# DeltaNet head preparation: k and q share one paired tile, with a fused Gram product and a shorter prep schedule

A Trainium2 kernel in Tile, reviewed for correctness before it was run.

## The reference

~~~python
import jax, jax.numpy as jnp
from jax import lax
import numpy as np
D_MODEL = 1024
BATCH = 1
SEQ = 1024
DEPTH = 2
N_MIXERS = 2
N_A_LAYERS = (DEPTH + 1) // 2
N_B_LAYERS = DEPTH // 2
DN_HEADS = 8
DN_HEAD_DIM = 128
DN_KEY = DN_HEADS * DN_HEAD_DIM
DN_VAL = DN_HEADS * DN_HEAD_DIM
DN_QKV = 2 * DN_KEY + DN_VAL
DN_IN = DN_QKV + DN_VAL + 2 * DN_HEADS
DN_CONV = 4
DN_CHUNK = 64
CF_CH = D_MODEL
CF_KERNEL = 31
FF_DIM = 4 * D_MODEL
ALPHA = (2.0 * DEPTH) ** 0.25
BETA_INIT = (8.0 * DEPTH) ** -0.25
N_MOD = 6
LN_EPS = 1e-5
RMS_EPS = 1e-6
L2_EPS = 1e-6
kernel_name = "hybrid_gdn_conformer_deepnorm_adaln"
def layer_norm(x, g, b):
    xf = x.astype(jnp.float32)
    mu = jnp.mean(xf, axis=-1, keepdims=True)
    var = jnp.mean(jnp.square(xf - mu), axis=-1, keepdims=True)
    return ((xf - mu) * lax.rsqrt(var + LN_EPS) * g + b).astype(x.dtype)
def l2_normalize(x):
    xf = x.astype(jnp.float32)
    return xf * lax.rsqrt(jnp.sum(xf * xf, axis=-1, keepdims=True) + L2_EPS)
def causal_depthwise_conv(x, w):
    k, ch = w.shape
    return lax.conv_general_dilated(
        x, w.astype(x.dtype)[:, None, :], window_strides=(1,), padding=((k - 1, 0),),
        dimension_numbers=('NWC', 'WIO', 'NWC'), feature_group_count=ch)
def gated_delta_rule(q, k, v, g, beta):
    b, s, h, dk = q.shape
    dv = v.shape[-1]
    c = DN_CHUNK
    n = s // c
    f32 = jnp.float32
    def chunks(t):
        t = t.astype(f32).reshape((b, n, c, h) + t.shape[3:])
        return jnp.moveaxis(t, 3, 1)
    q, k, v, g, beta = chunks(q), chunks(k), chunks(v), chunks(g), chunks(beta)
    q = q * (dk ** -0.5)
    gam = jnp.cumsum(g, axis=-1)
    causal = jnp.tril(jnp.ones((c, c), dtype=bool))
    strict = jnp.tril(jnp.ones((c, c), dtype=bool), -1)
    diff = gam[..., :, None] - gam[..., None, :]
    decay = jnp.exp(jnp.where(causal, diff, -jnp.inf))
    kb = k * beta[..., None]
    a_kk = jnp.where(strict, jnp.einsum('bhncd,bhnsd->bhncs', kb, k) * decay, 0.0)
    eye = jnp.eye(c, dtype=f32)
    t_inv = lax.linalg.triangular_solve(eye + a_kk, jnp.broadcast_to(eye, a_kk.shape),
                                        left_side=True, lower=True)
    u = jnp.matmul(t_inv, v * beta[..., None])
    w = jnp.matmul(t_inv, kb * jnp.exp(gam)[..., None])
    a_qk = jnp.einsum('bhncd,bhnsd->bhncs', q, k) * decay
    q_dec = q * jnp.exp(gam)[..., None]
    k_dec = k * jnp.exp(gam[..., -1:] - gam)[..., None]
    g_last = jnp.exp(gam[..., -1])
    def step(state, xs):
        u_i, w_i, a_i, qd_i, kd_i, gl_i = xs
        v_new = u_i - jnp.einsum('bhck,bhkv->bhcv', w_i, state)
        o_i = (jnp.einsum('bhck,bhkv->bhcv', qd_i, state)
               + jnp.einsum('bhcs,bhsv->bhcv', a_i, v_new))
        state = state * gl_i[..., None, None] + jnp.einsum('bhck,bhcv->bhkv', kd_i, v_new)
        return state, o_i
    xs = tuple(jnp.moveaxis(t, 2, 0) for t in (u, w, a_qk, q_dec, k_dec, g_last))
    s0 = jnp.zeros((b, h, dk, dv), f32)
    _, o = lax.scan(step, s0, xs)
    return jnp.transpose(o, (1, 0, 3, 2, 4)).reshape(b, s, h, dv)
def deltanet_mixer(h, w_in, conv_w, a_log, dt_bias, norm_w, w_out):
    b, s, _ = h.shape
    proj = h @ w_in
    qkv, z, bt, at = jnp.split(proj, [DN_QKV, DN_QKV + DN_VAL, DN_QKV + DN_VAL + DN_HEADS], axis=-1)
    qkv = jax.nn.silu(causal_depthwise_conv(qkv, conv_w))
    q, k, v = jnp.split(qkv, [DN_KEY, 2 * DN_KEY], axis=-1)
    q = l2_normalize(q.reshape(b, s, DN_HEADS, DN_HEAD_DIM))
    k = l2_normalize(k.reshape(b, s, DN_HEADS, DN_HEAD_DIM))
    v = v.reshape(b, s, DN_HEADS, DN_HEAD_DIM)
    beta = jax.nn.sigmoid(bt.astype(jnp.float32))
    g = -jnp.exp(a_log.astype(jnp.float32)) * jax.nn.softplus(at.astype(jnp.float32) + dt_bias)
    o = gated_delta_rule(q, k, v, g, beta)
    o = o * lax.rsqrt(jnp.mean(o * o, axis=-1, keepdims=True) + RMS_EPS) * norm_w
    o = o * jax.nn.silu(z.reshape(b, s, DN_HEADS, DN_HEAD_DIM).astype(jnp.float32))
    return o.reshape(b, s, DN_VAL).astype(h.dtype) @ w_out
def conformer_conv_mixer(h, w_in, dw_w, dw_b, ln_g, ln_b, w_out):
    val, gate = jnp.split(h @ w_in, 2, axis=-1)
    u = val * jax.nn.sigmoid(gate)
    u = causal_depthwise_conv(u, dw_w) + dw_b
    u = jax.nn.silu(layer_norm(u, ln_g, ln_b))
    return u @ w_out
def sq_relu_mlp(h, w1, w2):
    return jnp.square(jax.nn.relu(h @ w1)) @ w2
def setup_inputs(seed: int = 0) -> dict:
    key = jax.random.key(seed)
    ks = jax.random.split(key, 24)
    nrm = jax.random.normal
    f32 = jnp.float32
    x = nrm(ks[0], (BATCH, SEQ, D_MODEL), f32)
    c = nrm(ks[1], (BATCH, D_MODEL), f32)
    ada_w = nrm(ks[2], (DEPTH, D_MODEL, N_MOD * D_MODEL), f32) * (0.1 * D_MODEL ** -0.5)
    ada_b = nrm(ks[3], (DEPTH, N_MOD * D_MODEL), f32) * 0.01
    ln_g = 1.0 + 0.01 * nrm(ks[4], (DEPTH, 2, D_MODEL), f32)
    ln_b = 0.01 * nrm(ks[5], (DEPTH, 2, D_MODEL), f32)
    dn_w_in = nrm(ks[6], (N_A_LAYERS, D_MODEL, DN_IN), f32) * D_MODEL ** -0.5
    dn_conv_w = nrm(ks[7], (N_A_LAYERS, DN_CONV, DN_QKV), f32) * DN_CONV ** -0.5
    dn_a_log = jnp.log(jax.random.uniform(ks[8], (N_A_LAYERS, DN_HEADS), f32, 1.0, 16.0))
    dt = jnp.exp(jax.random.uniform(ks[9], (N_A_LAYERS, DN_HEADS), f32, float(np.log(1e-3)), float(np.log(1e-1))))
    dn_dt_bias = dt + jnp.log(-jnp.expm1(-dt))
    dn_norm_w = 1.0 + 0.01 * nrm(ks[10], (N_A_LAYERS, DN_HEAD_DIM), f32)
    dn_w_out = nrm(ks[11], (N_A_LAYERS, DN_VAL, D_MODEL), f32) * (BETA_INIT * DN_VAL ** -0.5)
    cf_w_in = nrm(ks[12], (N_B_LAYERS, D_MODEL, 2 * CF_CH), f32) * D_MODEL ** -0.5
    cf_dw_w = nrm(ks[13], (N_B_LAYERS, CF_KERNEL, CF_CH), f32) * CF_KERNEL ** -0.5
    cf_dw_b = 0.01 * nrm(ks[14], (N_B_LAYERS, CF_CH), f32)
    cf_ln_g = 1.0 + 0.01 * nrm(ks[15], (N_B_LAYERS, CF_CH), f32)
    cf_ln_b = 0.01 * nrm(ks[16], (N_B_LAYERS, CF_CH), f32)
    cf_w_out = nrm(ks[17], (N_B_LAYERS, CF_CH, D_MODEL), f32) * (BETA_INIT * CF_CH ** -0.5)
    ff_w1 = nrm(ks[18], (DEPTH, D_MODEL, FF_DIM), f32) * D_MODEL ** -0.5
    ff_w2 = nrm(ks[19], (DEPTH, FF_DIM, D_MODEL), f32) * (BETA_INIT * FF_DIM ** -0.5)
    return {"x": x, "c": c, "ada_w": ada_w, "ada_b": ada_b, "ln_g": ln_g, "ln_b": ln_b,
            "dn_w_in": dn_w_in, "dn_conv_w": dn_conv_w, "dn_a_log": dn_a_log,
            "dn_dt_bias": dn_dt_bias, "dn_norm_w": dn_norm_w, "dn_w_out": dn_w_out,
            "cf_w_in": cf_w_in, "cf_dw_w": cf_dw_w, "cf_dw_b": cf_dw_b, "cf_ln_g": cf_ln_g,
            "cf_ln_b": cf_ln_b, "cf_w_out": cf_w_out, "ff_w1": ff_w1, "ff_w2": ff_w2}
def reference(x, c, ada_w, ada_b, ln_g, ln_b, dn_w_in, dn_conv_w, dn_a_log, dn_dt_bias,
              dn_norm_w, dn_w_out, cf_w_in, cf_dw_w, cf_dw_b, cf_ln_g, cf_ln_b, cf_w_out,
              ff_w1, ff_w2):
    cond = jax.nn.silu(c)
    for i in range(DEPTH):
        mod = cond @ ada_w[i] + ada_b[i]
        sh1, sc1, gt1, sh2, sc2, gt2 = [m[:, None, :] for m in jnp.split(mod, N_MOD, axis=-1)]
        h = x * (1.0 + sc1) + sh1
        j = i // N_MIXERS
        if i % N_MIXERS == 0:
            y = deltanet_mixer(h, dn_w_in[j], dn_conv_w[j], dn_a_log[j], dn_dt_bias[j],
                               dn_norm_w[j], dn_w_out[j])
        else:
            y = conformer_conv_mixer(h, cf_w_in[j], cf_dw_w[j], cf_dw_b[j], cf_ln_g[j],
                                     cf_ln_b[j], cf_w_out[j])
        x = layer_norm(ALPHA * x + (1.0 + gt1) * y, ln_g[i, 0], ln_b[i, 0])
        h = x * (1.0 + sc2) + sh2
        x = layer_norm(ALPHA * x + (1.0 + gt2) * sq_relu_mlp(h, ff_w1[i], ff_w2[i]), ln_g[i, 1], ln_b[i, 1])
    return x
_drawn_inputs = setup_inputs
def setup_inputs(seed=0):
    import zlib
    import numpy as np
    out = dict(_drawn_inputs(seed))
    spreads = {}
    factors = {'ada_b': 4.273,
     'ln_g': 2.77,
     'dn_norm_w': 36.327,
     'cf_dw_b': 8.0,
     'cf_ln_g': 64.0,
     'cf_ln_b': 64.0,
     'ln_b': 6.63}
    for name, (base, spread) in spreads.items():
        noise = np.random.default_rng([zlib.crc32(name.encode()), seed]).standard_normal(out[name].shape)
        drawn = base * np.exp(spread * noise) if base else spread * noise
        out[name] = __import__('jax').numpy.asarray(drawn.astype(out[name].dtype))
    for name, factor in factors.items():
        out[name] = (out[name] * factor).astype(out[name].dtype)
    return out
~~~

## The kernel before

This version passed the check below.

Parts that the change does not touch are left out, as marked.

~~~python
from contextlib import ExitStack
import numpy as np
import concourse.bass as bass
import concourse.tile as tile
from concourse import mybir
from concourse._compat import with_exitstack
F32 = mybir.dt.float32
F32R = mybir.dt.float32r
AF = mybir.ActivationFunctionType
ALU = mybir.AluOpType
PSUM = bass.MemoryType.PSUM
DRAM = bass.MemoryType.DRAM
P = 128
D = 1024
S = 1024
KT = D // P
HALF = 512
NH = 8
NCH = S // P
NC2 = NCH // 2
CONV = 4
CFK = 31
ALPHA = 4.0 ** 0.25
LN_EPS = 1e-5
RMS_EPS = 1e-6
L2_EPS = 1e-6
NB = 16
TL = 4
TS = 1
UB = 4
W_HI = 0.4696
W_LO = 0.6631
CONV_AT = (0.04, 0.0952, 0.1701, 0.2145, 0.3287)
PREP_AT = (-0.0922, -0.0063, 0.0109, 0.0442, 0.1551, 0.1822, 0.2501, 0.4031, 0.7425, 0.7828, 0.8401, 0.9083, 1.542)
DECAY_AT = (0.6769, 0.9619, 1.1256)
SUB_AT = 0.298
INV_AT = (
    0.0574, 0.2093, 0.25, 0.3372, 0.3589, 0.4297, 0.4435, 0.5718, 0.5945, 0.6543, 0.6832, 0.7381, 0.759, 0.7958,
    0.8358, 0.9055, 0.9108,
)
SCAN_AT = (
    -0.063, 0.0438, 0.0646, 0.0737, 0.1923, 0.1957, 0.2624, 0.275, 0.3428, 0.3708, 0.4601, 0.5212, 0.5543,
    0.5599, 0.6235, 0.6467, 0.679, 0.6933, 0.7165, 0.7298, 0.7456, 0.7805, 0.8816, 0.8984,
)
OUT_AT = (0.2955, 0.4211, 0.5883, 0.6113)
Z_AT = 0.076
DNO_AT = 0.0843
OG_AT = 4.8655
LATE_AT = (18.6148, 20.1732)
G0_AT = (-1.8177, -1.2288, -0.9117, -0.897, -0.6826, 0.1901, 0.5393, 0.6095, 0.7137)
FIRST_AT = (
    (-1.6342, -1.402, -1.3873, -1.1607, -0.4242), (-1.4535, -1.0235, -0.7953, -0.7828, -0.7674), (-0.9557, -0.7,
    -0.6574, -0.6087, -0.4834), (-0.8506, -0.606, -0.4536, -0.3976, -0.3709), (-0.6438, -0.3957, -0.3245,
    -0.2865, 0.6422), (-0.4803, -0.2705, -0.0426, 0.116, 0.2239), (-0.1979, 0.1019, 0.225, 0.6354, 0.7399),
)
W_FIRST = ((-1.2498, -0.7983, -0.4996),)
H0_AT = (0.8992, 1.98, 2.4218, 2.6956, 3.874, 4.2736, 6.2935, 6.8047)
G1_AT = (-0.0095, 0.088, 0.1601, 0.2135, 0.3241, 0.487, 0.7341, 0.7578, 1.2185, 1.3557)
PLAN = {
    0: (3, 0, ()), 1: (1, 4, ()), 2: (1, 2, ()), 3: (0, 2, ()), 4: (3, 0, ()), 5: (3, 0, ()), 7: (4, 0, ()), 8:
    (4, 0, ()), 14: (2, 1, ()), 15: (2, 1, ()), 16: (0, 2, ()), 17: (0, 2, (3,)), 18: (0, 0, (6, 0, 4, 7, 1)),
}
EACH = ((8, 5, 0, 0, 8, 5, 3, 9), (0, 0, 0, 0, 2, 15, 12, 7))
COVER = (11, 17, 9)
W_LEAD = (3.0597, 1.4266, 1.2767)
ADA_DENSE = 38
ADA_AT = (-0.869, 0.4221)
UP_AT = (0.2023, 0.2482, 0.2618, 0.3053)
RES_AT = (0.009,)
CF_AT = (0.0578, 0.4814, 0.1517)
TAP = (0.2267, 0.255)
LN = {
    'ln00_0': (0.077, 0.6353, 3.0871, 4.463, 0.3766), 'ln00_1': (0.6338, 0.3126, 3.008, 3.9046, 0.446),
    'ln01_0': (0.4583, 0.4111, 3.2284, 4.2898, 0.3693), 'ln01_1': (0.7274, 0.4273, 3.0443, 4.3616, 0.3873),
    'lncf0': (0.4636, 0.2638, 3.5923, 4.2059, 0.3626), 'lncf1': (0.2138, 0.6109, 3.1126, 4.2226, 0.4417),
    'ln10_0': (0.3567, 0.5683, 3.1074, 4.1425, 0.3701), 'ln10_1': (0.2831, 0.3342, 2.6848, 3.9202, 0.4583),
}
TOK_AT = (0.0336, 0.0339, 0.0617, 0.4138)
ROWS_AT = (-0.2768, -0.2717)
BACK_AT = (-0.1782, 0.0453, 0.5048, 0.7384, 0.8678, 0.9365)
LAST_AT = (
# ... lines 82 to 84 left out
FIN_AT = (
# ... lines 86 to 88 left out
C_ADAB = 0
C_LNG = C_ADAB + 96
C_LNB = C_LNG + 32
C_CONV = C_LNB + 32
C_NORM = C_CONV + 96
C_DW = C_NORM + 1
C_DWB = C_DW + 8 * CFK
C_CG = C_DWB + 8
C_CB = C_CG + 8
NCOLS = C_CB + 8
K_TRI = 0
K_STR = 1
K_LOW = 2
NCONST = 3
CONSTW = P + NCONST * P + NB * NB + 8
@with_exitstack
def tile_hybrid(ctx, tc, xT, c, adaT, cols, rows, gates, w_gate, w_first, w_dn, w_dno, w_cf, w_cfo,
                w_1, w_2, consts, out):
    nc = tc.nc
    ve, sc, te, gp = nc.vector, nc.scalar, nc.tensor, nc.gpsimd
    uid = [0]
    def nm(s):
        uid[0] += 1
        return f"{s}_{uid[0]}"
    class Bufs:
        def __init__(self, name, **tags):
            self.stack = ExitStack()
            self.pool, self.tags = self.stack.enter_context(tc.tile_pool(name=name, bufs=1)), tags
        def __call__(self, tag, n=HALF, dt=F32, p=P):
            return self.pool.tile([p, n] if isinstance(n, int) else [p] + n, dt, name=nm(tag), tag=tag,
                                  bufs=self.tags.get(tag, 1))
        def close(self):
            self.stack.close()
    hb = Bufs("act", tz=3, lo=20)
    wb = Bufs("weights", raw=3, whi=2, wlo=2)
    cb = Bufs("const")
    sm = Bufs("small", st=2, mv=2, lnst=2, lnrow=2, rs=2, nb=2, ssk=2, ssq=2, nk=2, br2=6, eq=6, gl=6, ss=3)
    sm("pad", 96)
    dr = ctx.enter_context(tc.tile_pool(name="dr", bufs=1, space=DRAM))
    pstack = ExitStack()
    banks = {}
    def psum_phase(**tags):
        pstack.close()
        banks["pool"] = pstack.enter_context(tc.tile_pool(name=nm("psum"), bufs=1, space=PSUM))
        banks.update(tags)
    def bank(tag):
        return banks["pool"].tile([P, HALF], F32, name=nm(tag), tag=tag, bufs=banks[tag])
    psum_phase(pd=2, pp=2, pi=2, ps=2)
    def blk(j):
        return slice(j * P, (j + 1) * P)
    def half_of(hf):
        return slice(hf * HALF, (hf + 1) * HALF)
    count = {}
    def did(*key):
# ... lines 143 to 147 left out
    def raw_tile(ap):
        raw = wb("raw", 1024)
        nc.sync.dma_start(raw, ap)
        return raw
    def ada(l, j, k, raw=None):
        if raw is None:
            raw = raw_tile(adaT[l, j * KT + k])
        else:
            nc.sync.dma_start(raw, adaT[l, j * KT + k])
        ada_sum(raw, l, j, k)
    def ada_sum(raw, l, j, k):
        did("ada", l, j)
        ve.tensor_tensor_reduce(out=raw, in0=raw, in1=condb, op0=ALU.mult, op1=ALU.add,
                                scale=1.0, scalar=0.0, accum_out=mod[l][j][:, k:k + 1])
        a = C_ADAB + l * 48 + j * KT + k
        m = mod[l][j][:, k:k + 1]
        ve.scalar_tensor_tensor(m, m, 1.0 if j in (1, 2, 4, 5) else 0.0, col[:, a:a + 1], op0=ALU.add, op1=ALU.add)
    ada_left = [(l, j, k) for l, j in ((0, 2), (0, 3), (0, 4), (0, 5), (1, 0), (1, 1), (1, 2), (1, 3), (1, 4), (1, 5))
                for k in range(KT)]
# ... lines 167 to 169 left out
    def load_w(ap):
# ... lines 171 to 174 left out
        ve.tensor_tensor(lo, raw, hi.bitcast(F32), op=ALU.subtract)
        return hi, lo
    def mm3(ps, w, off, acts, first=True, last=True):
        n = len(acts)
        for i, (ah, al) in enumerate(acts):
            s_ = slice(off + i * P, off + (i + 1) * P)
            te.matmul(ps, lhsT=w[0][:, s_], rhs=ah, start=(first and i == 0), stop=False)
            te.matmul(ps, lhsT=w[0][:, s_], rhs=al, start=False, stop=False)
            te.matmul(ps, lhsT=w[1][:, s_], rhs=ah, start=False, stop=(last and i == n - 1))
    H = [[None] * KT, [None] * KT]
    AX = [[None] * KT, [None] * KT]
    def ax_tile(k, hf):
        return hb(f"ax{k}_{hf}")
    def lo_of(lo, x32, hi):
        ve.tensor_tensor(lo, x32, hi.bitcast(F32), op=ALU.subtract)
# ... lines 190 to 194 left out
    def power(o, i, e):
        gp.tensor_tensor(o, i, expo[e][:, 0:i.shape[1]], op=ALU.pow)
    def resid(ps, k, hf, g):
        ve.scalar_tensor_tensor(AX[hf][k], ps, g[:, k:k + 1], AX[hf][k], op0=ALU.mult, op1=ALU.add)
    def x_again(k, hf):
        AX[hf][k] = ax_tile(k, hf)
        nc.sync.dma_start(AX[hf][k], xT[k][:, half_of(hf)])
        gp.tensor_scalar(AX[hf][k], AX[hf][k], ALPHA, None, op0=ALU.mult)
    nc.sync.dma_start(condb, c.broadcast_to([P, D]))
    sc.activation(condb, condb, AF.Silu)
    col = cb("col", NCOLS)
    nc.sync.dma_start(col, cols)
    def h0(k, hf, b=None):
        b = b or hb
        t = b("tz")
        nc.sync.dma_start(t, xT[k][:, half_of(hf)])
        s_, b_ = mod[0][1][:, k:k + 1], mod[0][0][:, k:k + 1]
        x32 = b("tz")
        sc.activation(x32, t, AF.Identity, bias=b_, scale=s_)
        put_h(k, hf, lambda hi: sc.activation(hi, t, AF.Identity, bias=b_, scale=s_), x32)
    sb = Bufs("start", raw=6, tz=6)
    first = [bank(t) for t in ("pd", "pd", "pp", "pp", "pi", "pi", "ps", "ps")]
    for k in range(KT):
        ada(0, 0, k, sb("raw", D))
        ada(0, 1, k, sb("raw", D))
        h0(k, 0, sb)
        w = load_w(w_first[k])
        for n, ps in enumerate(first):
            mm3(ps, w, n * P, [H[0][k]], k == 0, k == KT - 1)
    sb.close()
    ident = cb("ident", P)
    nc.sync.dma_start(ident, consts[:, 0:P])
    dp = Bufs("dnp")
    kcl = dp("kcl", CONSTW - P)
    nc.sync.dma_start(kcl, consts[:, P:])
    kc = kcl[:, 0:NCONST * P].rearrange("p (n m) -> p n m", m=P)
    low16 = kc[:, K_LOW, :]
    eye = kcl[:, NCONST * P:NCONST * P + NB * NB]
    blk_mask = kcl[:, NCONST * P + NB * NB:]
    gate_c = cb("gate_c", [2, NH])
    nc.sync.dma_start(gate_c, gates.rearrange("(o a) h -> o a h", o=1).broadcast_to([P, 2, NH]))
    expo = {}
    for e in (0.5, -0.5):
        expo[e] = cb(nm("expo"), NC2)
        gp.memset(expo[e], e)
    db = Bufs("dn", pre=2, k=4, q=4, v=2, NT=2, A=2, Xc=2, o=2, gb=2, Rt=2, vt=2)
    VC = [P, NC2, P]
    GS = [P, NH, NC2]
    future = dp("future", P)
    ve.tensor_scalar(future, kc[:, K_TRI, :], -1.0, 1.0e30, op0=ALU.add, op1=ALU.mult)
    nea = dp("nea", NH)
    sc.activation(nea, gate_c[:, 0, :], AF.Exp)
    ve.tensor_scalar(nea, nea, -1.0, None, op0=ALU.mult)
    hist = dp("hist", [24, CONV - 1])
    gp.memset(hist, 0.0)
    states = [dp(f"S{h}", P) for h in range(NH)]
    beta, gam, negam, kdec, gdr = {}, {}, {}, {}, {}
    def v3(t):
        return t.rearrange("p (c m) -> p c m", m=P)
    def bc_col(t2d):
        return t2d.unsqueeze(2).broadcast_to(VC)
    def flat(t):
        return t.rearrange("p h c -> p (h c)")
    def token_gates(hf):
        if hf == 0:
            ps = first[0]
        else:
            ps = yield
        gt = hb("tz")
        sc.copy(gt[0:16, :], ps[0:16, :])
        yield
        gps = bank("pp")
        for j in range(NC2):
            te.transpose(gps[:, j * 16:(j + 1) * 16], gt[0:16, blk(j)], ident[0:16, 0:16])
        yield
        gv = gps[:, 0:64].rearrange("p (c t h) -> p t h c", t=2, h=NH)
        def tile_(name):
            return dp(f"{name}{hf}", [NH, NC2])
        b_, gx, gy, gz, gq, gcol = [tile_(n) for n in ("beta", "gx", "gy", "gz", "gq", "gcol")]
        sc.activation(b_, gv[:, 0], AF.Sigmoid)
        ve.tensor_tensor(gx, gv[:, 1], gate_c[:, 1, :].unsqueeze(2).broadcast_to(GS), op=ALU.add)
        yield
        sc.activation(gy, gx, AF.Abs)
        sc.activation(gy, gy, AF.Exp, scale=-1.0)
        yield
        gp.tensor_scalar(gz, gy, 2.0, None, op0=ALU.add)
        yield
        ve.reciprocal(gz, gz)
        gp.tensor_mul(gy, gy, gz)
        gp.tensor_mul(gz, gy, gy)
        gp.tensor_scalar(gq, gz, 2.0 / 19.0, 2.0 / 17.0, op0=ALU.mult, op1=ALU.add)
# ... lines 286 to 293 left out
        n = NH * NC2
        ps = bank("pp")
        te.matmul(ps[:, 0:n], lhsT=kc[:, K_TRI, :], rhs=flat(gcol), start=True, stop=True)
        te.matmul(ps[:, n:2 * n], lhsT=kc[:, K_STR, :], rhs=flat(gcol), start=True, stop=True)
        yield
        gm, ng, kd = [tile_(x) for x in ("gam", "negam", "kdec")]
        ve.tensor_copy(flat(gm), ps[:, 0:n])
        sc.activation(flat(kd), ps[:, n:2 * n], AF.Exp)
        sc.activation(ng, gm, AF.Exp)
        yield
        ve.tensor_scalar(ng, ng, -1.0, None, op0=ALU.mult)
        ps = bank("pp")
        te.transpose(ps[0:n, 0:P], flat(gm), ident)
        yield
        grow = dp("grow", P, p=n)
        ve.tensor_copy(grow, ps[0:n, 0:P])
        d = dr.tile([NH, HALF], F32, name=nm("gdr"))
        nc.sync.dma_start(d.rearrange("h (c p) -> (h c) p", p=P), grow)
        beta[hf], gam[hf], negam[hf], kdec[hf], gdr[hf] = b_, gm, ng, kd, d
        yield
    def split_w(ap, d, b=wb):
        raw = raw_tile(ap)
        yield
        hi = b("whi", 1024, F32R)
        sc.copy(hi, raw)
        yield
        lo = b("wlo", 1024, F32R)
        ve.tensor_tensor(lo, raw, hi.bitcast(F32), op=ALU.subtract)
        d["w"] = (hi, lo)
        yield
    def dense_mm(d, hf, v):
        ps = bank("pd")
        for j in range(KT):
            assert count.get(("h", hf, j), 0) == v
            mm3(ps, d["w"], j * P, [H[hf][j]], j == 0, j == KT - 1)
            if j == KT - 1:
                d["ps"] = ps
            yield
    def conv(d, nt, hf, tag, out):
        ps = d["ps"]
        pre = db("pre", HALF + CONV - 1)
        gp.tensor_copy(pre[:, 0:CONV - 1], hist[:, nt, :])
        sc.copy(pre[:, CONV - 1:], ps)
        if hf == 0:
            gp.tensor_copy(hist[:, nt, :], pre[:, HALF:])
        a = db(tag)
        b_ = C_CONV + nt * CONV
        sc.activation(a, ps, AF.Copy, scale=col[:, b_ + 3:b_ + 4])
        yield
        for j in range(3):
            ve.scalar_tensor_tensor(a, pre[:, j:j + HALF], col[:, b_ + j:b_ + j + 1], a,
                                    op0=ALU.mult, op1=ALU.add)
            yield
        sc.activation(a, a, AF.Silu)
        out[tag] = a
        yield
    def z_out(d, h, hf):
        AX[hf][h] = ax_tile(h, hf)
        sc.activation(AX[hf][h], d["ps"], AF.Silu)
        yield
    def dno_out(d, k, hf):
        need("ada", 0, 2, n=KT)
        resid(d["ps"], k, hf, mod[0][2])
        yield
    def temp(kind, u):
        i = {"V": u % 2, "kd": 2 + u % 3, "E": 5 + u % 3}[kind]
        return hb(f"ax{i}_{1 if u < 10 else 0}")
    def head_decay(u, d):
        hf, h = divmod(u, NH)
        gb = db("gb")
        nc.sync.dma_start(gb, gdr[hf][h:h + 1, :].broadcast_to([P, HALF]))
        yield
        E = temp("E", u)
        for j in range(NC2):
            ve.scalar_tensor_tensor(E[:, blk(j)], gb[:, blk(j)], gam[hf][:, h, j:j + 1], future,
                                    op0=ALU.subtract, op1=ALU.min)
        yield
        sc.activation(E, E, AF.Exp)
        sc.activation(gb, gb, AF.Exp)
        gl = d["gl"] = sm("gl", NC2)
        gp.tensor_copy(gl, v3(gb)[:, :, P - 1])
        d["E"], d["gb"] = E, gb
        yield
    def head_prep(u, d):
        hf, h = divmod(u, NH)
        k = d["k"]
        kd = temp("kd", u)
        ssk, ssq = sm("ssk", NC2), sm("ssq", NC2)
        ps = bank("pp")
        for j in range(NC2):
            te.transpose(ps[:, blk(j)], k[:, blk(j)], ident)
        yield
        for j in range(NC2):
            sc.activation(kd[:, blk(j)], ps[:, blk(j)], AF.Square, accum_out=ssk[:, j:j + 1])
        gp.tensor_scalar(ssk, ssk, L2_EPS, None, op0=ALU.add)
        yield
        g = bank("pp")
        for j in range(NC2):
            te.matmul(g[:, blk(j)], lhsT=k[:, blk(j)], rhs=k[:, blk(j)], start=True, stop=True)
        yield
        nk = sm("nk", NC2)
        power(nk, ssk, 0.5)
        br2 = d["br2"] = sm("br2", NC2)
        ve.reciprocal(br2, ssk)
        ve.tensor_mul(br2, br2, beta[hf][:, h, :])
        yield
        NT = d["NT"] = db("NT")
        for j in range(NC2):
            ve.scalar_tensor_tensor(NT[:, blk(j)], g[:, blk(j)], br2[:, j:j + 1], d["E"][:, blk(j)],
                                    op0=ALU.mult, op1=ALU.mult)
        pitch = 8 * (NB * P + NB)
        d_in = dr.tile([NC2, pitch], F32, name=nm("d_in"), tag="d_in", bufs=2)
        nc.sync.dma_start(bass.AP(d_in.tensor, d_in.offset, [[P, P], [pitch, NC2], [1, P]]), v3(NT))
        A = d["A"] = db("A", [NB, NB], p=32)
        nc.sync.dma_start(A, bass.AP(d_in.tensor, d_in.offset, [[NB * P + NB, 32], [P, NB], [1, NB]]))
        yield
        for j in range(NC2):
            sc.activation(kd[:, blk(j)], ps[:, blk(j)], AF.Copy, scale=kdec[hf][:, h, j:j + 1])
        d["kd"] = kd
        yield
        ps = bank("pp")
        for j in range(NC2):
            te.transpose(ps[:, blk(j)], d["q"][:, blk(j)], ident)
        yield
        for j in range(NC2):
            sc.activation(ps[:, blk(j)], ps[:, blk(j)], AF.Square, accum_out=ssq[:, j:j + 1])
        gp.tensor_scalar(ssq, ssq, L2_EPS, None, op0=ALU.add)
        yield
        vn = hb("lo")
        ps = bank("pp")
        for j in range(NC2):
            te.transpose(ps[:, blk(j)], d["v"][:, blk(j)], ident)
        yield
        ve.tensor_tensor(v3(vn), v3(ps), bc_col(nk), op=ALU.mult)
        d["vn"] = vn
        eq = d["eq"] = sm("eq", NC2)
        ve.tensor_scalar(eq, ssq, RMS_EPS * P, None, op0=ALU.mult)
        yield
        g = bank("pp")
        for j in range(NC2):
            te.matmul(g[:, blk(j)], lhsT=k[:, blk(j)], rhs=d["q"][:, blk(j)], start=True, stop=True)
        yield
        ve.tensor_tensor(d["E"], g, d["E"], op=ALU.mult)
        d["kq"] = d["E"]
        yield
        ve.tensor_tensor(d["q"], d["q"], d["gb"], op=ALU.mult)
        d["qs"] = d["q"]
        yield
    def head_sub(u, d):
        A, XX, T = d["A"], db("X", [2, NB, NB], p=32), db("T", [NB, NB], p=32)
        X = XX[:, 0]
        gp.tensor_copy(X, eye[0:32].rearrange("p (a b) -> p a b", a=NB))
        for i in range(NB - 1):
            sh = [32, i + 1, NB - 1 - i]
            t = T[:, 0:i + 1, i + 1:]
            gp.tensor_tensor(t, X[:, 0:i + 1, i:i + 1].broadcast_to(sh), A[:, i:i + 1, i + 1:].broadcast_to(sh),
                             op=ALU.mult)
            gp.tensor_tensor(X[:, 0:i + 1, i + 1:], X[:, 0:i + 1, i + 1:], t, op=ALU.subtract)
        gp.tensor_copy(XX[:, 1], X.rearrange("p a b -> p b a"))
        n = 32 * NB * NB
        d_out = dr.tile([2, n], F32, name=nm("d_out"), tag="d_out", bufs=2)
        nc.sync.dma_start(bass.AP(d_out.tensor, d_out.offset, [[NB * NB, 32], [n, 2], [1, NB * NB]]),
                          XX.rearrange("p t a b -> p t (a b)"))
        Xc = d["Xc"] = db("Xc", [2 * NC2, NB])
        nc.sync.dma_start(Xc, bass.AP(d_out.tensor, d_out.offset, [[NB, P], [8 * NB * NB, 2 * NC2], [1, NB]]))
        yield
    def head_inv(u, d):
        NT = d["NT"]
        V, VT, W = temp("V", u), db("VT"), db("W")
        sh = [P, NC2, 8, NB]
        for i, (e, t) in enumerate(((ve, V), (ve, VT))):
            e.tensor_tensor(t.rearrange("p (c j b) -> p c j b", c=NC2, j=8),
                            d["Xc"][:, i * NC2:(i + 1) * NC2].unsqueeze(2).broadcast_to(sh),
                            blk_mask.unsqueeze(1).unsqueeze(3).broadcast_to(sh), op=ALU.mult)
        yield
        def transposed(n):
            ps = bank("pi")
            for j in range(NC2):
                te.transpose(ps[0:n, j * n:(j + 1) * n], V[0:n, j * P:j * P + n], ident[0:n, 0:n])
            yield
            sc.copy(VT[0:n].rearrange("p (c m) -> p c m", c=NC2)[:, :, 0:n],
                    ps[0:n, 0:NC2 * n].rearrange("p (c m) -> p c m", c=NC2))
            yield
        def at(t, j, r, c, n):
            return t[r:r + n, j * P + c:j * P + c + n]
        ps = bank("pi")
        for j in range(NC2):
            te.matmul(ps[:, blk(j)], lhsT=NT[:, blk(j)], rhs=VT[:, blk(j)], start=True, stop=True)
        yield
        ve.tensor_tensor(v3(W), v3(ps), low16.unsqueeze(1).broadcast_to(VC), op=ALU.mult)
        yield
        ps = bank("pi")
        for j in range(NC2):
            te.matmul(ps[:, blk(j)], lhsT=W[:, blk(j)], rhs=V[:, blk(j)], start=True, stop=True)
        yield
        ve.tensor_tensor(V, V, ps, op=ALU.subtract)
        yield
        for b_, n in ((32, P), (64, 64)):
            yield from transposed(n)
            w = bank("pi")
            for j in range(NC2):
                for r in range(0, P, 2 * b_):
                    te.matmul(at(w, j, r + b_, r, b_), lhsT=at(NT, j, r, r + b_, b_), rhs=at(VT, j, r, r, b_),
                              start=True, stop=True)
            yield
            for r in range(0, P, 2 * b_):
                sc.copy(v3(W)[r + b_:r + 2 * b_, :, r:r + b_], v3(w)[r + b_:r + 2 * b_, :, r:r + b_])
            yield
            x = bank("pi")
            for j in range(NC2):
                for r in range(0, P, 2 * b_):
                    te.matmul(at(x, j, r, r + b_, b_), lhsT=at(W, j, r + b_, r, b_), rhs=at(V, j, r + b_, r + b_, b_),
                              start=True, stop=True)
            yield
            for r in range(0, P, 2 * b_):
                sc.activation(v3(V)[r:r + b_, :, r + b_:r + 2 * b_], v3(x)[r:r + b_, :, r + b_:r + 2 * b_], AF.Copy,
                              scale=-1.0)
            if n == 64:
                d["V"] = V
            yield
    def head_scan(u, d):
        hf, h = divmod(u, NH)
        k, vn = d["k"], d["vn"]
        o_tok = db("o")
        ss = sm("ss", NC2)
        need("scan", h, n=hf)
        St = states[h]
        for j in range(NC2):
            ch = hf * NC2 + j
            cs = blk(j)
            if ch == 0:
                Rt = vn[:, cs]
                yield
            else:
                pp = bank("ps")
                te.matmul(pp[:, 0:P], lhsT=k[:, cs], rhs=St, start=True, stop=True)
                yield
                Rt = db("Rt", P)
                ve.scalar_tensor_tensor(Rt, pp[:, 0:P], negam[hf][:, h, j:j + 1], vn[:, cs], op0=ALU.mult, op1=ALU.add)
            yield
            pu = bank("ps")
            te.matmul(pu[:, 0:P], lhsT=d["V"][:, cs], rhs=Rt, start=True, stop=True)
            yield
            vt = db("vt", P)
            ve.tensor_scalar(vt, pu[:, 0:P], d["br2"][:, j:j + 1], None, op0=ALU.mult)
            yield
            if ch < NCH - 1:
                pS = bank("ps")
                te.matmul(pS[:, 0:P], lhsT=d["kd"][:, cs], rhs=vt, start=True, stop=True)
            po = bank("ps")
            if ch:
                te.matmul(po[:, 0:P], lhsT=d["qs"][:, cs], rhs=St, start=True, stop=False)
            te.matmul(po[:, 0:P], lhsT=d["kq"][:, cs], rhs=vt, start=(ch == 0), stop=True)
            yield
            if ch < NCH - 1:
                if ch == 0:
                    ve.tensor_copy(St, pS[:, 0:P])
                else:
                    ve.scalar_tensor_tensor(St, St, d["gl"][:, j:j + 1], pS[:, 0:P], op0=ALU.mult, op1=ALU.add)
            sc.copy(o_tok[:, cs], po[:, 0:P])
# ... lines 554 to 558 left out
    def head_out(u, d):
# ... lines 560 to 563 left out
        yield
        ve.tensor_tensor(v3(o), v3(o), bc_col(ss), op=ALU.mult)
        yield
        ps = bank("ps")
        for j in range(NC2):
            te.transpose(ps[:, blk(j)], o[:, blk(j)], ident)
        yield
        ve.scalar_tensor_tensor(AX[hf][h], ps, col[:, C_NORM:C_NORM + 1], AX[hf][h], op0=ALU.mult, op1=ALU.mult)
# ... lines 572 to 577 left out
    def add(lab, g, *times):
        for t_ in times:
            events.append((t_, len(events), lab, g))
    def spaced(a, b, n):
        return [a + (b - a) * i / n for i in range(n)]
    last = list(W_FIRST)
    def tile_events(lab, ap, hf, t0, dur, post, *post_at):
        d = {}
        add(lab, split_w(ap, d), *last.pop(0))
        if not last:
            last.append((t0 - dur, t0 + W_HI * dur, t0 + W_LO * dur))
        add(lab, dense_mm(d, hf, 2 if lab == "dno0" else 1), *[t0 + (i + 0.5) * dur / KT for i in range(KT)])
        add(lab, post(d), *[t0 + dur + p_ for p_ in post_at])
    def proj_events(u, tag, t0, dur):
# ... lines 592 to 610 left out
    def dno_events(k, t0, dur):
        x_at, r_at = (LATE_AT[0], LATE_AT[1] - t0 - dur) if k in (1, 2, 5) else (t0 - 0.3, DNO_AT)
        add("dno0", once(x_new, k), x_at)
        add("dno0", once(ada_some, 1), t0)
# ... lines 615 to 618 left out
    for i, (u, t_) in enumerate(order[:7]):
        nt = {"q": 0, "k": 8, "v": 16}[t_] + u % NH
        add(f"proj0{u}", conv({"ps": first[1 + i]}, nt, 0, t_, heads[u]), *FIRST_AT[i])
    plan = {t_: PLAN.get(t_, (3, 0 if t_ < 12 else 1, ())) for t_ in range(19)}
    done = 7
    zs = 0
# ... lines 625 to 640 left out
    for u in range(2 * NH):
        n = f"{u // 8}{u % 8}"
        add("prep" + n, head_decay(u, heads[u]), *[max(u + p_, 0.98 + p_ / 100) for p_ in DECAY_AT])
        add("prep" + n, head_prep(u, heads[u]), *[u + 1 + p_ for p_ in PREP_AT])
        add("inv" + n, head_sub(u, heads[u]), u + 1 + SUB_AT)
        add("inv" + n, head_inv(u, heads[u]), *[u + 2 + p_ for p_ in INV_AT])
# ... lines 647 to 662 left out
    with tc.manual_schedule(engines={mybir.EngineType.PE, mybir.EngineType.DVE, mybir.EngineType.Activation}):
        for _, _, _, g in sorted(events, key=lambda e: e[:2]):
            next(g, None)
    db.close()
    dp.close()
    psum_phase(pd=3, pp=5)
    lb = Bufs("ln", tl=TL)
    mb = Bufs("mlp", xh=4, xl=4, ts=TS, cv=8, u=UB)
    chist = cb("chist", [KT, CFK - 1])
    gp.memset(chist, 0.0)
    CV = [[None] * KT, [None] * KT]
# ... lines 674 to 676 left out
    def ver(hf):
        return goal.get(("ln", hf), 0)
    def dense(lab, w_dram, t0, dur, mm, n, *posts):
        d = {}
        turn[0] = (turn[0] + 1) % 3
        add(lab, split_w(w_dram, d, lb if turn[0] == 0 else wb), *[t0 - o * dur for o in W_LEAD])
        add(lab, mm(d), *[t0 + (i + 0.5) * dur / n for i in range(n)])
        if ada_todo and (t0 < ADA_DENSE or t0 % 2 == 0):
# ... lines 685 to 693 left out
    def wide_mm(hf, v):
        def mm(d):
            ps = bank("pd")
            for j in range(KT):
                need("h", hf, n=(v - 1) * KT + j + 1)
# ... lines 699 to 701 left out
                if j % 2:
                    yield
        return mm
    def res_post(ps, k, hf, l, j, v):
        goal["ax", hf] = goal.get(("ax", hf), 0) + 1
        def post(d):
# ... lines 708 to 711 left out
            yield
        return post
    def out_job(lab, w_dram, k, hf, l, t0, v):
        dense(lab, w_dram[k], t0, 1.0, wide_mm(hf, v), 4, (res_post(0, k, hf, l, 2, v), 1.0, RES_AT))
    def up_job(l, ci, f, hf, hid, t0):
        v = ver(hf)
        def post(d):
# ... lines 719 to 727 left out
            lo_of(lo, s_, hi)
            hid.append((hi, lo))
            yield
        dense(f"m{l}_up{hf}", w_1[l, ci * 4 + f], t0, 1.0, wide_mm(hf, v), 4, (post, 1.0, UP_AT))
    def hid_mm(hid, late, c0=0, c1=HALF):
        def mm(d):
            ps = [bank("pd"), bank("pd")]
            steps = [(0, 0, 2), (0, 2, 4), (1, 0, 2), (1, 2, 4)]
            if late:
                steps = [(0, 0, 3), (1, 0, 3), (0, 3, 4), (1, 3, 4)]
            for j, a, b in steps:
# ... lines 739 to 743 left out
                yield
        return mm
    def dn_job(l, ci, q, hf, hid, t0):
        ends = (0.75 if q == 0 else 0.5, 1.0)
        dense(f"m{l}_dn{hf}", w_2[l, ci, q], t0, 1.0, hid_mm(hid, q == 0), 4,
              *[(res_post(j, q * 2 + j, hf, l, 5, ver(hf)), ends[j], RES_AT) for j in range(2)])
    def cf_job(hf, ct, t0):
# ... lines 751 to 757 left out
        def post():
            sg = hb("tz")
            sc.activation(sg, d[1], AF.Sigmoid)
            yield
            u = mb("u", HALF + CFK - 1)
            gp.tensor_copy(u[:, 0:CFK - 1], chist[:, ct, :])
            need("cf", ct, n=hf)
            ve.tensor_tensor(u[:, CFK - 1:], d[0], sg, op=ALU.mult)
            if hf == 0:
                gp.tensor_copy(chist[:, ct, :], u[:, HALF:])
            did("cf", ct)
            yield
            cv = mb("cv")
            b_ = C_DW + ct * CFK
            sc.activation(cv, u[:, CFK - 1:], AF.Identity, bias=col[:, C_DWB + ct:C_DWB + ct + 1],
                          scale=col[:, b_ + CFK - 1:b_ + CFK])
            yield
            for j in range(CFK - 1):
                ve.scalar_tensor_tensor(cv, u[:, j:j + HALF], col[:, b_ + j:b_ + j + 1], cv,
                                        op0=ALU.mult, op1=ALU.add)
                if j == CFK - 2:
# ... lines 779 to 786 left out
    def ln_stats(r, tt, d, rs, nb):
        st = sm("st", [2, 6])
        pss = d["ps"] = []
        for g in range(2):
            ps = bank("pp")
            for j in range(4):
                te.transpose(ps[:, blk(j)], r[g * 4 + j][:, blk(tt)], ident)
            pss.append(ps)
            yield
            if g == 0:
# ... lines 797 to 806 left out
    def ln_job(lab, hf, src, evac, t0):
        n_ax = goal.get(("ax", hf), 0)
        key = ("cv" if src is CV else "ax", hf)
        n = KT if src is CV else n_ax
        s, ds = {}, [{} for _ in range(4)]
        def tok(tt):
            need(*key, n=n if lab == "ln00_0" else n - 4)
            if not s:
                s["st"] = sm("lnst", [2, 4])
            stats = ln_stats(src[hf], tt, ds[tt], s["st"][:, 0, tt:tt + 1], s["st"][:, 1, tt:tt + 1])
# ... lines 817 to 820 left out
        def rows_():
            assert all("rs" in d for d in ds)
            s["r"] = list(src[hf])
            ps = bank("pp")
            te.transpose(ps[0:8, 0:P], s["st"].rearrange("p a t -> p (a t)"), ident)
            yield
            t = sm("lnrow", P, p=8)
            sc.copy(t, ps[0:8, 0:P])
            d = dr.tile([8, P], F32, name=nm("lnd"), tag="lnd", bufs=2)
            nc.sync.dma_start(d, t)
            s["b"] = [hb("lo"), hb("lo")]
            for a in range(2):
                nc.sync.dma_start(s["b"][a], bass.AP(d.tensor, d.offset + a * HALF, [[0, P], [1, HALF]]))
            yield
        def back(k):
# ... lines 836 to 848 left out
    def mod_cols(l, which):
        a = (l * 2 + which) * KT
        g, b = col[:, C_LNG + a:C_LNG + a + KT], col[:, C_LNB + a:C_LNB + a + KT]
        i = 0 if which else 3
        for j in (i, i + 1):
            need("ada", l + which, j, n=KT)
        shift, scale = mod[l + which][i:i + 2]
        o = cb(f"lnc{l}_{which}", [4, KT])
        gp.tensor_mul(o[:, 0], g, scale)
        gp.tensor_mul(o[:, 1], b, scale)
        gp.tensor_add(o[:, 1], o[:, 1], shift)
        gp.tensor_scalar(o[:, 2], g, ALPHA, None, op0=ALU.mult)
# ... lines 861 to 863 left out
    def ln_mod(lab, hf, l, which, t0):
        def evac(k, t):
            sg, sb, ag, ab = [lnc[l, which][:, i, k:k + 1] for i in range(4)]
            hi, lo = hb(f"hh{k}_{hf}", dt=F32R), hb("lo", dt=F32R)
            sc.activation(hi, t, AF.Identity, bias=sb, scale=sg)
            yield
            AX[hf][k] = ax_tile(k, hf)
            sc.activation(AX[hf][k], t, AF.Identity, bias=ab, scale=ag)
            did("axn", hf)
            yield
            sc.activation(t, t, AF.Identity, bias=sb, scale=sg)
            yield
            lo_of(lo, t, hi)
            H[hf][k] = (hi, lo)
            did("h", hf)
            yield
        if (l, which) not in seen:
            seen.add((l, which))
            add(lab, once(mod_cols, l, which), t0 + LN[lab][3] - 3.0)
        ln_job(lab, hf, AX, evac, t0)
    seen = set()
    def ln_silu(lab, hf, t0):
        def evac(k, t):
            sc.activation(t, t, AF.Silu, bias=col[:, C_CB + k:C_CB + k + 1], scale=col[:, C_CG + k:C_CG + k + 1])
            yield
            hi, lo = hb(f"hh{k}_{hf}", dt=F32R), hb("lo", dt=F32R)
# ... lines 890 to 899 left out
    def tick(n=1):
        now[0] += n
        return now[0] - n
    def pieces(l, ci, hf):
        hid = []
        return [lambda t, f=f: up_job(l, ci, f, hf, hid, t) for f in range(4)] + \
               [lambda t, q=q: dn_job(l, ci, q, hf, hid, t) for q in range(KT // 2)]
    rest = [k for k in (1, 2, 5) if k not in PLAN[18][2]]
    for k in rest:
        add("dno0", once(x_again, k, 0), -3.0)
# ... lines 910 to 951 left out
    def load_rows():
        for i in range(2):
            for g in range(2):
                t = mb("cv")
                nc.sync.dma_start(t, rows[i:i + 1, half_of(g)].broadcast_to([P, HALF]))
                rw.append(t)
    def ln_last(hf, tt, n):
# ... lines 959 to 1048 left out
def kernel(**inputs):
# ... lines 1050 to 1054 left out
    for name, a in layout(**{k: np.asarray(v) for k, v in inputs.items()}).items():
        a = np.ascontiguousarray(a)
        arrays[f"in_{name}_dram"] = a
        args.append(nc.dram_tensor(f"in_{name}_dram", a.shape, mybir.dt.from_np(a.dtype), kind="ExternalInput").ap())
    args.append(nc.dram_tensor("out_0_dram", (S, D), F32, kind="ExternalOutput").ap())
# ... lines 1060 to 1064 left out
~~~

## The change

The change stores each head's convolved k and q side by side in one `[2, HALF]` tile of tag `kq`. One matmul per chunk, with k stationary and the pair moving, then gives both the k·k and the k·q blocks. Two such chunks fill one `pp` bank, so two banks replace the separate `g` banks. The separate k·q stage disappears, the `kd` scaling moves up beside the squares, and `PREP_AT` shrinks from thirteen times to eleven.

~~~diff
--- before.py
+++ after.py
@@ -30,9 +30,9 @@
 UB = 4
 W_HI = 0.4696
 W_LO = 0.6631
 CONV_AT = (0.04, 0.0952, 0.1701, 0.2145, 0.3287)
-PREP_AT = (-0.0922, -0.0063, 0.0109, 0.0442, 0.1551, 0.1822, 0.2501, 0.4031, 0.7425, 0.7828, 0.8401, 0.9083, 1.542)
+PREP_AT = (-0.0922, -0.0063, 0.0109, 0.0442, 0.1, 0.1551, 0.2501, 0.4031, 0.7425, 0.7828, 1.542)
 DECAY_AT = (0.6769, 0.9619, 1.1256)
 SUB_AT = 0.298
 INV_AT = (
     0.0574, 0.2093, 0.25, 0.3372, 0.3589, 0.4297, 0.4435, 0.5718, 0.5945, 0.6543, 0.6832, 0.7381, 0.759, 0.7958,
@@ -236,9 +236,9 @@
     expo = {}
     for e in (0.5, -0.5):
         expo[e] = cb(nm("expo"), NC2)
         gp.memset(expo[e], e)
-    db = Bufs("dn", pre=2, k=4, q=4, v=2, NT=2, A=2, Xc=2, o=2, gb=2, Rt=2, vt=2)
+    db = Bufs("dn", pre=2, kq=4, v=2, NT=2, A=2, Xc=2, o=2, gb=2, Rt=2, vt=2)
     VC = [P, NC2, P]
     GS = [P, NH, NC2]
     future = dp("future", P)
     ve.tensor_scalar(future, kc[:, K_TRI, :], -1.0, 1.0e30, op0=ALU.add, op1=ALU.mult)
@@ -335,9 +335,14 @@
         gp.tensor_copy(pre[:, 0:CONV - 1], hist[:, nt, :])
         sc.copy(pre[:, CONV - 1:], ps)
         if hf == 0:
             gp.tensor_copy(hist[:, nt, :], pre[:, HALF:])
-        a = db(tag)
+        if tag == "v":
+            a = db(tag)
+        else:
+            if "pair" not in out:
+                out["pair"] = db("kq", [2, HALF])
+            a = out["pair"][:, 0 if tag == "k" else 1]
         b_ = C_CONV + nt * CONV
         sc.activation(a, ps, AF.Copy, scale=col[:, b_ + 3:b_ + 4])
         yield
         for j in range(3):
@@ -385,32 +390,41 @@
         yield
         for j in range(NC2):
             sc.activation(kd[:, blk(j)], ps[:, blk(j)], AF.Square, accum_out=ssk[:, j:j + 1])
         gp.tensor_scalar(ssk, ssk, L2_EPS, None, op0=ALU.add)
-        yield
-        g = bank("pp")
-        for j in range(NC2):
-            te.matmul(g[:, blk(j)], lhsT=k[:, blk(j)], rhs=k[:, blk(j)], start=True, stop=True)
+        for j in range(NC2):
+            sc.activation(kd[:, blk(j)], ps[:, blk(j)], AF.Copy, scale=kdec[hf][:, h, j:j + 1])
+        d["kd"] = kd
+        yield
+        def gram(i):
+            g = bank("pp").rearrange("p (c t m) -> p c t m", c=2, t=2)
+            for j in range(2):
+                c_ = blk(i * 2 + j)
+                te.matmul(g[:, j], lhsT=k[:, c_], rhs=d["pair"][:, :, c_], start=True, stop=True)
+            return g
+        g = [gram(0)]
         yield
         nk = sm("nk", NC2)
         power(nk, ssk, 0.5)
         br2 = d["br2"] = sm("br2", NC2)
         ve.reciprocal(br2, ssk)
         ve.tensor_mul(br2, br2, beta[hf][:, h, :])
         yield
+        g.append(gram(1))
+        yield
         NT = d["NT"] = db("NT")
         for j in range(NC2):
-            ve.scalar_tensor_tensor(NT[:, blk(j)], g[:, blk(j)], br2[:, j:j + 1], d["E"][:, blk(j)],
+            ve.scalar_tensor_tensor(NT[:, blk(j)], g[j // 2][:, j % 2, 0], br2[:, j:j + 1], d["E"][:, blk(j)],
                                     op0=ALU.mult, op1=ALU.mult)
         pitch = 8 * (NB * P + NB)
         d_in = dr.tile([NC2, pitch], F32, name=nm("d_in"), tag="d_in", bufs=2)
         nc.sync.dma_start(bass.AP(d_in.tensor, d_in.offset, [[P, P], [pitch, NC2], [1, P]]), v3(NT))
         A = d["A"] = db("A", [NB, NB], p=32)
         nc.sync.dma_start(A, bass.AP(d_in.tensor, d_in.offset, [[NB * P + NB, 32], [P, NB], [1, NB]]))
-        yield
-        for j in range(NC2):
-            sc.activation(kd[:, blk(j)], ps[:, blk(j)], AF.Copy, scale=kdec[hf][:, h, j:j + 1])
-        d["kd"] = kd
+        E = v3(d["E"])
+        for i in range(2):
+            ve.tensor_tensor(E[:, i * 2:i * 2 + 2], g[i][:, :, 1], E[:, i * 2:i * 2 + 2], op=ALU.mult)
+        d["kq"] = d["E"]
         yield
         ps = bank("pp")
         for j in range(NC2):
             te.transpose(ps[:, blk(j)], d["q"][:, blk(j)], ident)
@@ -427,15 +441,8 @@
         ve.tensor_tensor(v3(vn), v3(ps), bc_col(nk), op=ALU.mult)
         d["vn"] = vn
         eq = d["eq"] = sm("eq", NC2)
         ve.tensor_scalar(eq, ssq, RMS_EPS * P, None, op0=ALU.mult)
-        yield
-        g = bank("pp")
-        for j in range(NC2):
-            te.matmul(g[:, blk(j)], lhsT=k[:, blk(j)], rhs=d["q"][:, blk(j)], start=True, stop=True)
-        yield
-        ve.tensor_tensor(d["E"], g, d["E"], op=ALU.mult)
-        d["kq"] = d["E"]
         yield
         ve.tensor_tensor(d["q"], d["q"], d["gb"], op=ALU.mult)
         d["qs"] = d["q"]
         yield
~~~

## The check

The check is the build for the chip, then a run in the instruction-level simulator with its race detector on. The run must end, and the outputs must be finite and agree with the reference within bounds. The ways it can end:

A. it passes
B. a data race: two accesses to the same memory (SBUF, PSUM or DRAM) that nothing orders, a PSUM bank conflict among them
C. a semaphore race: a wait that different increments can meet, or an increment or clear that is not ordered with a wait and can change what the wait sees
D. deadlock or hang: instructions wait on each other for ever, whether the build finds the cycle, the simulator stops, or the run times out
E. NaN or inf turns up in an output or on the way
F. wrong values: finite, but they differ from the reference by more than the check allows
G. a read of memory that was never written or still holds another tile's data, or an access out of bounds
H. the build refuses the kernel: no space, an operand or instruction that the hardware rules do not allow, or a check of the builder such as low-precision accumulation
I. the chip stops the program with an error

## The review, before the run

**Stage count.** The new `head_prep` has eleven yields and `PREP_AT` has eleven increasing times. Safe.

**Indices.** `gram(i)` puts chunk `i*2+j` at `g[:, j]`, with t=0 for k·k and t=1 for k·q. NT reads `g[j // 2][:, j % 2, 0]`, and the E product reads `g[i][:, :, 1]` against `E[:, i*2:i*2+2]`. NT reads E before DVE overwrites it. Output and moving operand are both [128, 2, 128], and two products fill one 2 KiB bank. Every product is a single start/stop matmul, so clearing written-bits costs nothing. Safe.

**kd.** `kd` is overwritten after the Square dump on the same engine. `kdec` exists before the first prep of its half. Safe.

**q written before the Gram.** `gram(0)` now reads q at u+1.0109. Heads 4 to 6 are among the tightest. With three jobs per slot in k, q, v order, q's Silu is at u+0.667+0.3287 = u+0.995, which is earlier. Safe but close.

**PSUM `pp`, two slots.** The k transposes are released at u+0.9937. `gram(0)` takes one slot and `gram(1)` the other. Both are freed at u+1.1551, before the q transposes at 1.2501. With its projection ending between about 7.0 and 7.25, the second half's `token_gates` fits between these.

**SBUF size.** Four tiles of 4 KiB replace eight of 2 KiB. Unchanged.

**Lifetime of `kq`, four slots: least trust.** Separate tags let k go at its last read, the `pp` matmul of the last chunk in `head_scan`. A pair is held until the `po` matmul has read `qs`. `SCAN_AT` has six times per chunk. With scan u based at u+3, k's last read is at u+3.7165 and q's at u+3.8816. The pair is claimed at the earlier of the two convolutions, k's `sc.activation(a, ps, AF.Copy, ...)`.

Seven projections come first, and `PLAN` then gives totals of 21, 25, 29 and 32 after slots 6, 7, 8 and 9. Slot 9 therefore holds v of head 9, k of head 10 and q of head 10, each a third of a slot. The k job ends at 9.667, and its convolution starts at 9.667+0.04 = 9.707. Heads 6, 7, 8 and 9 hold all four pairs then, so head 10 must wait for head 6.

Before the change that wait ended with the PE matmul at 9.7165, and nothing lay between that needed ACT. Now it ends with `po` at 9.8816. The block of `tc.manual_schedule` over PE, DVE and Activation keeps each of these streams in traced order. Inside that window is head 7's inverse:
- ACT copies VT at 9.759, in `transposed`, behind the blocked activation.
- PE issues `te.matmul(at(w, ...), ..., rhs=at(VT, ...))` at 9.7958, which needs that copy.
- PE reaches head 6's `po` only at 9.8816, behind that matmul.

ACT waits for the pair, the pair waits for `po`, `po` waits behind the inverse matmul, and that matmul waits for ACT. The cycle closes. Slots 10 and 11 have the same pattern. In slot 8, head 9's k convolution is at 8.79, after the VT copy at 8.759, so it only stalls.

The doubt is that `order`, the slot spacing and the scan's base time lie in omitted lines. The k, q, v order is supported by prep needing k at u+0.9078 and, before the change, q at u+1.2501. Sixteen heads over nineteen slots support the u+3 base.

**Races and numerics.** Tile orders all of these accesses, and the arithmetic is the same fp32 products. No new NaN source appears.

A 0.25, B 0.01, C 0.005, D 0.64, E 0.01, F 0.02, G 0.025, H 0.035, I 0.005

Forecast: D

## The result

The version deadlocked.

~~~text
DeadlockException: Deadlock detected!
Tile pre_898_4244 (needed by I-4245, InstTensorCopy from kernel.py::335) is waiting for a slot of tag 'pre' of pool 'dn' (bufs=2); all of that tag's slots are held by pre_840_3987, pre_868_4101.
Tile gb_913_4335 (needed by I-4336, InstDMACopy from kernel.py::369) is waiting for a slot of tag 'gb' of pool 'dn' (bufs=2); all of that tag's slots are held by gb_759_3599, gb_836_3971.
Tile X_968_4555 (needed by I-4557, InstTensorCopy from kernel.py::452) is waiting for a slot of tag 'X' of pool 'dn' (bufs=1); all of that tag's slots are held by X_889_4186.
Tile raw_893_4228 (needed by I-4229, InstDMACopy from kernel.py::150) is waiting for a slot of tag 'raw' of pool 'weights' (bufs=3); all of that tag's slots are held by raw_816_3864, raw_835_3969, raw_865_4092.
Tile kq_841_3990 (needed by I-3991, InstActivation from kernel.py::346) is waiting for a slot of tag 'kq' of pool 'dn' (bufs=4); all of that tag's slots are held by kq_553_2602, kq_645_3035, kq_698_3312, kq_772_3648.
If the tiles on a line above must be live at the same time, raise bufs= for their tag or give some of them another tag.
  line 1067, in kernel: with _tile.TileContext(nc) as tc:
~~~

## The repair

A later version passed the same check. Against the failing version:

~~~diff
--- before.py
+++ after.py
@@ -25,19 +25,19 @@
 RMS_EPS = 1e-6
 L2_EPS = 1e-6
 NB = 16
 TL = 4
 TS = 1
 UB = 4
 W_HI = 0.4696
 W_LO = 0.6631
 CONV_AT = (0.04, 0.0952, 0.1701, 0.2145, 0.3287)
-PREP_AT = (-0.0922, -0.0063, 0.0109, 0.0442, 0.1, 0.1551, 0.2501, 0.4031, 0.7425, 0.7828, 1.542)
+PREP_AT = (-0.0922, -0.0063, 0.0442, 0.085, 0.11, 0.1551, 0.2501, 0.4031, 0.7425, 0.7828, 1.542)
 DECAY_AT = (0.6769, 0.9619, 1.1256)
 SUB_AT = 0.298
 INV_AT = (
     0.0574, 0.2093, 0.25, 0.3372, 0.3589, 0.4297, 0.4435, 0.5718, 0.5945, 0.6543, 0.6832, 0.7381, 0.759, 0.7958,
     0.8358, 0.9055, 0.9108,
 )
 SCAN_AT = (
     -0.063, 0.0438, 0.0646, 0.0737, 0.1923, 0.1957, 0.2624, 0.275, 0.3428, 0.3708, 0.4601, 0.5212, 0.5543,
     0.5599, 0.6235, 0.6467, 0.679, 0.6933, 0.7165, 0.7298, 0.7456, 0.7805, 0.8816, 0.8984,
@@ -51,20 +51,19 @@
 FIRST_AT = (
     (-1.6342, -1.402, -1.3873, -1.1607, -0.4242), (-1.4535, -1.0235, -0.7953, -0.7828, -0.7674), (-0.9557, -0.7,
     -0.6574, -0.6087, -0.4834), (-0.8506, -0.606, -0.4536, -0.3976, -0.3709), (-0.6438, -0.3957, -0.3245,
     -0.2865, 0.6422), (-0.4803, -0.2705, -0.0426, 0.116, 0.2239), (-0.1979, 0.1019, 0.225, 0.6354, 0.7399),
 )
 W_FIRST = ((-1.2498, -0.7983, -0.4996),)
 H0_AT = (0.8992, 1.98, 2.4218, 2.6956, 3.874, 4.2736, 6.2935, 6.8047)
 G1_AT = (-0.0095, 0.088, 0.1601, 0.2135, 0.3241, 0.487, 0.7341, 0.7578, 1.2185, 1.3557)
 PLAN = {
-    0: (3, 0, ()), 1: (1, 4, ()), 2: (1, 2, ()), 3: (0, 2, ()), 4: (3, 0, ()), 5: (3, 0, ()), 7: (4, 0, ()), 8:
-    (4, 0, ()), 14: (2, 1, ()), 15: (2, 1, ()), 16: (0, 2, ()), 17: (0, 2, (3,)), 18: (0, 0, (6, 0, 4, 7, 1)),
+    0: (3, 0, ()), 1: (1, 4, ()), 2: (1, 2, ()), 3: (0, 2, ()), 4: (3, 0, ()), 5: (3, 0, ()), 16: (0, 2, ()), 17: (0, 2, (3,)), 18: (0, 0, (6, 0, 4, 7, 1)),
 }
 EACH = ((8, 5, 0, 0, 8, 5, 3, 9), (0, 0, 0, 0, 2, 15, 12, 7))
 COVER = (11, 17, 9)
 W_LEAD = (3.0597, 1.4266, 1.2767)
 ADA_DENSE = 38
 ADA_AT = (-0.869, 0.4221)
 UP_AT = (0.2023, 0.2482, 0.2618, 0.3053)
 RES_AT = (0.009,)
 CF_AT = (0.0578, 0.4814, 0.1517)
@@ -395,25 +394,25 @@
             sc.activation(kd[:, blk(j)], ps[:, blk(j)], AF.Copy, scale=kdec[hf][:, h, j:j + 1])
         d["kd"] = kd
         yield
         def gram(i):
             g = bank("pp").rearrange("p (c t m) -> p c t m", c=2, t=2)
             for j in range(2):
                 c_ = blk(i * 2 + j)
                 te.matmul(g[:, j], lhsT=k[:, c_], rhs=d["pair"][:, :, c_], start=True, stop=True)
             return g
-        g = [gram(0)]
-        yield
         nk = sm("nk", NC2)
         power(nk, ssk, 0.5)
         br2 = d["br2"] = sm("br2", NC2)
         ve.reciprocal(br2, ssk)
         ve.tensor_mul(br2, br2, beta[hf][:, h, :])
+        yield
+        g = [gram(0)]
         yield
         g.append(gram(1))
         yield
         NT = d["NT"] = db("NT")
         for j in range(NC2):
             ve.scalar_tensor_tensor(NT[:, blk(j)], g[j // 2][:, j % 2, 0], br2[:, j:j + 1], d["E"][:, blk(j)],
                                     op0=ALU.mult, op1=ALU.mult)
         pitch = 8 * (NB * P + NB)
         d_in = dr.tile([NC2, pitch], F32, name=nm("d_in"), tag="d_in", bufs=2)
~~~

## Which parts matter

Each of these was run through the same check:

- only the part of the repair at lines 34 to 34 (from `PREP_AT = (-0.0922, -0.0063, 0.0109, 0.0442, 0.1, 0.1551, 0.2501, 0.40`) of the failing version: deadlocked, as before
- only the part of the repair at lines 60 to 61 (from `0: (3, 0, ()), 1: (1, 4, ()), 2: (1, 2, ()), 3: (0, 2, ()), 4: (3, 0, `) of the failing version: gave wrong values ("output 0 (1, 1024, 1024): relative error 4.948e-01 (under 2e-2 is asked for); farthest at (0, 611, 865): 9.123954772949219 for -3.394559144973755")
- the repair without its part at lines 34 to 34 (from `PREP_AT = (-0.0922, -0.0063, 0.0109, 0.0442, 0.1, 0.1551, 0.2501, 0.40`) of the failing version: gave wrong values ("output 0 (1, 1024, 1024): relative error 4.948e-01 (under 2e-2 is asked for); farthest at (0, 611, 865): 9.123954772949219 for -3.394559144973755")
- the repair without its part at lines 60 to 61 (from `0: (3, 0, ()), 1: (1, 4, ()), 2: (1, 2, ()), 3: (0, 2, ()), 4: (3, 0, `) of the failing version: deadlocked, as before

## Why

**The fault.** `db = Bufs("dn", pre=2, kq=4, ...)` replaces `k=4, q=4` by four slots for pairs. The bytes are equal, but the lifetimes are not. `out["pair"] = db("kq", [2, HALF])` makes one tile per head. It is first written by whichever of the k and q convolutions runs first, and freed only after the last read of either half.

The last read of k is the `pp` matmul of a scan's final chunk, at 0.7165 in `SCAN_AT`. The last read of q, as `qs`, is the `po` matmul at 0.8816.

**Code order.** This assumes the order k, q, v, equal spacing within a slot and a scan base of u+3, all of which lie in omitted lines. The failing `PLAN` gives four projections in slots 7 and 8, so 21, 25, 29 and 32 are done after slots 6 to 9. Slot 9 then carries v9, k10 and q10. The four pairs belong to heads 6 to 9. In code order:

- 9.707: k10's `sc.activation(a, ps, AF.Copy, ...)`, on ACT, the first write of head 10's pair (the waiter).
- 9.759: ACT's copy into VT for head 7's inverse.
- 9.7958: PE's matmul with `rhs=at(VT, j, r, r, b_)`, which reads that copy.
- 9.8816: PE's `po` matmul of head 6, the last read of the holder.

The waiter stands before the holder's last read, and `tc.manual_schedule` covers PE, DVE and Activation. ACT waits for a pair, and the pair waits for `po`. `po` stands behind the inverse matmul, which needs a copy standing behind the blocked activation.

With separate tags, k10 waited only for the matmul at 9.7165, before the VT copy. q10, at about 10.04, came after 9.8816.

**The message.** Its `kq` line names I-3991, an InstActivation at line 346, which is that activation. All four slots are held. `pre_840` takes the name just before `kq_841`, so it belongs to the same convolution call. The `pre`, `gb`, `X` and `raw` lines read as the pile-up behind the stopped engines.

**The repair.** The `PLAN` lines remove the deadlock. Alone they no longer deadlock, and the repair without them deadlocks as before. Dropping the entries for slots 7, 8, 14 and 15 brings the defaults back. By the same arithmetic slot t then projects head t from 7 to 15. k10's convolution moves to about 10.373, after head 6's `po`. The request now follows the release, so this is a cure within four slots.

The new `PREP_AT` and the moved `g = [gram(0)]` do not remove the deadlock: `PREP_AT` alone deadlocks, and so do the two together without the `PLAN` lines. They answer a hazard of the new `PLAN`. `gram` reads `d["pair"]`, which exists before q is finished, so tracing a too-early read raises no error, and the read is traced ahead of q's Silu.

In slots 12 to 15 the default `(3, 0 if t_ < 12 else 1, ())` adds a z job. If z comes first, q ends at 0.75 and its Silu falls at 1.0787. `PLAN` alone puts `gram(0)` at 1.0109. The repair without its `PREP_AT` puts it at 1.0442. Both lie after q's last tap at 0.9645 and before the Silu, and both runs gave the identical error 4.948e-01, as this predicts. The repair puts `gram(0)` at 1.085. New `PLAN` and `PREP_AT` without the move would put it at 1.0442, so wrong values are expected (not run).

**Not settled.** The message does not say which head waits. Whether `kq=5` would fit and pass is not run.

## On a chip

The build stops on the cycle, so nothing reaches a chip. Were the same streams and slot waits emitted, they would be expected to hang there too: the Trainium skill's page "TensorE: Matmul & The Clock Gate" gives ScalarE a strict FIFO and keeps matmuls in program order, with only weight loads pulled ahead. That is reasoning from the page and the code; no chip run is shown.

## The review in hindsight

The review was right on the letter, the tag and the waiting instruction. The deciding step was to compare lifetimes, not bytes: "Separate tags let k go at its last read", while "A pair is held until the `po` matmul has read `qs`". It then listed what lies between 9.707 and 9.8816 and found the ACT copy at 9.759 feeding the PE matmul at 9.7958, which turns a wait into a cycle. It also separated slot 8, where the wait only stalls, from slot 9.

It marked `order`, the spacing and the scan base as inferred, and gave evidence for the order from the prep times and for the scan base from sixteen heads over nineteen slots; for the spacing it gave none. The message confirms the `kq` tag with four slots held and the activation at line 346; it does not confirm head 10 by name.

Its line on q before the Gram, "Safe but close", is not contradicted, because the wrong-value runs used a different `PLAN`. It did point at the margin that the later `PLAN` used up.

## What to carry to other kernels

When two tiles are merged into one, the slot lives from the earlier first write to the later last access. Equal bytes do not mean equal slots at a given time, so recount the live tiles along the schedule. Where engine order is fixed by hand, place each first write of a tag against the last access that frees its slot, and look for a dependence between engines in the gap. When the cure delays a producer, recheck every reader that takes the shared tile directly: here such a read gave wrong values, not an error.
